# A change to a kernel

A Trainium2 kernel in Tile. Each change is traced through the code before it is run; then its result is given, and at the end why.

## The inputs

From the reference program:

~~~python
D_MODEL = 1024
BATCH = 1
SEQ = 1024
DEPTH = 1
GRID_W = 64
CTX_LEN = 256
SSD_EXPAND = 2
D_INNER = SSD_EXPAND * D_MODEL
SSD_HEADDIM = 64
SSD_HEADS = D_INNER // SSD_HEADDIM
SSD_GROUPS = 4
SSD_STATE = 128
SSD_CONV = 5
SSD_CHUNK = 128
D_BC = SSD_GROUPS * SSD_STATE
D_XBC = D_INNER + 2 * D_BC
POOL_WINDOWS = (2, 4, 8, 16)
POOL_WIDTH = D_MODEL
POOL_GROUPS = len(POOL_WINDOWS)
POOL_GROUP_DIM = POOL_WIDTH // POOL_GROUPS
IN_SPLITS = (D_INNER, D_INNER + D_XBC, D_INNER + D_XBC + 2 * SSD_HEADS,
             D_INNER + D_XBC + 2 * SSD_HEADS + POOL_WIDTH)
IN_COLS = IN_SPLITS[-1] + 2 * D_MODEL
MOE_GROUPS = 4
MOE_EXPERTS_PER_GROUP = 8
MOE_EXPERTS = MOE_GROUPS * MOE_EXPERTS_PER_GROUP
MOE_TOP_K = 2
D_EXPERT = 512
MOE_BLOCK = 256
DEEPNORM_ALPHA = (2.0 * DEPTH) ** 0.25
DEEPNORM_BETA = (8.0 * DEPTH) ** -0.25
NORM_EPS = 1e-5
kernel_name = 'hybrid_ssd_pool_hmoe_prefix_dit'
~~~

## The kernel

This version passes the check below. Parts that the changes do not touch are left out, as marked.

~~~python
import math
from contextlib import ExitStack
import numpy as np
import concourse.bacc as bacc
import concourse.bass as bass
import concourse.tile as tile
from concourse import mybir
from concourse.bass_utils import run_bass_kernel_spmd
F32 = mybir.dt.float32
F32R = mybir.dt.float32r
I32 = mybir.dt.int32
AF = mybir.ActivationFunctionType
OP = mybir.AluOpType
AX = mybir.AxisListType
PSUM = bass.MemoryType.PSUM
DRAM = bass.MemoryType.DRAM
P = 128
D = 1024
KD = D // P
L = 1024
LC = 256
NT = L // P
NCT = LC // P
GW = 64
GR = L // GW
DI = 2048
NH = 32
NU = DI // P
# ... lines 29 to 32 left out
NE = 32
# ... lines 34 to 36 left out
ALPHA = 2.0 ** 0.25
EPS = 1e-5
NEG_BIG = -1.0e30
FIXED = (29, 30, 31)
FIX_CAP = 128
FIX_BASE = {e: i * FIX_CAP for i, e in enumerate(FIXED)}
NR = NE - len(FIXED)
N256, N128, N64, N32 = 5, 8, 12, 4
assert N256 + N128 + N64 + N32 == NR
CAPS = (256,) * N256 + (128,) * N128 + (64,) * N64 + (32,) * N32
ROW0 = len(FIXED) * FIX_CAP
STEPS = ((N256, 128), (N256 + N128, 64), (N256 + N128 + N64, 32), (NR, 32))
ORDER = []
SEQ = "QDSPDSPDSSPDSSPDSPSP"
def _plan():
# ... lines 52 to 54 left out
    while r < NR:
        ne = max(1, P // CAPS[r])
        n = max(1, CAPS[r] // P)
        kinds["D" if n == 2 else {1: "S", 2: "P", 4: "Q"}[ne]].append((r, row0, n, ne))
        row0 += n * P
        r += ne
    for c in SEQ:
        ORDER.append(kinds[c].pop(0))
    assert not any(kinds.values())
    return row0
NSTAT = _plan()
# ... lines 66 to 82 stand in the diff
SM_CW = 32
SM_CB = SM_CW + 24 * KCONV
SM_G = SM_CB + 24
SM_DS = SM_G + 16
SM_BG = SM_DS + 16
SM_PS = SM_BG + 16
SM_DTB = SM_PS + 8
SM_AL = SM_DTB + 1
SM_N = SM_AL + 1
C_ID, C_PRE, C_SUF, C_SSUF, C_SPRE, C_ONE = range(6)
def emit(tc, ins, out, dbg=None, stop=99):
    nc = tc.nc
    es = ExitStack()
    with es:
        _emit(tc, nc, es, ins, out, dbg or (lambda *a: None), stop)
def bcast_rows(ap2d, n=P):
    return bass.AP(tensor=ap2d.tensor, offset=ap2d.offset, ap=[[0, n]] + [list(x) for x in ap2d.ap])
def _emit(tc, nc, es, ins, out, dbg, stop):
    V, S, G, T, Q = nc.vector, nc.scalar, nc.gpsimd, nc.tensor, nc.sync
    def pool(name, bufs=1, side=None):
        return tc.tile_pool(name=name, bufs=bufs, side=side, reuse_waits="tile")
    const = es.enter_context(tc.tile_pool(name="const", bufs=1))
    dram = es.enter_context(tc.tile_pool(name="dram", bufs=1, space=DRAM))
    psum = es.enter_context(tc.tile_pool(name="psum", bufs=1, space=PSUM))
    def bank(tag, dtype=F32):
        return psum.tile([P, 512], dtype, name=tag, bufs=PS_BUFS[tag])
# ... lines 109 to 112 left out
    cst = const.tile([P, 6, P], F32, name="cst")
    Q.dma_start(cst, ins["cst"])
    ident = cst[:, C_ID, :]
    ones = cst[:, C_ONE, :]
    eps_c = const.tile([P, 1], F32, name="eps_c")
    G.memset(eps_c, EPS)
    def smc(i, n=1):
        return sm[:, i:i + n]
    sr_d = dram.tile([64, L], F32, name="sr_d")
# ... lines 122 to 128 stand in the diff
    ga_d = dram.tile([2 * KD, P, L], F32, name="ga_d")
    def split(hi, lo, src):
        S.activation(hi, src, AF.Copy)
        V.tensor_sub(lo, src, hi.bitcast(F32))
    def mm3(ps, lh, ll, rh, rl, start, stop, **kw):
# ... lines 134 to 139 stand in the diff
    hl = hpool.tile([P, KD, L], F32R, name="hl")
    ch = hpool.tile([P, KD, LC], F32R, name="ch")
# ... lines 142 to 148 stand in the diff
    def load_block(src):
        raw = wpool.tile([P, KD, P], F32, name="wraw", bufs=NWR)
        Q.dma_start(raw.rearrange("p k c -> p (k c)"), src)
        hi = wpool.tile([P, KD, P], F32R, name="whi", bufs=2)
        lo = wpool.tile([P, KD, P], F32R, name="wlo", bufs=2)
        with tc.high_priority(offset=HP):
            split(hi, lo, raw)
        return hi, lo
# ... lines 157 to 167 left out
        ps = bank("mm")
# ... lines 169 to 176 left out
    def t8(shape, name, dtype=F32):
        return p1.tile([P] + shape, dtype, name=name, tag="b8", bufs=NB8)
    def t5(shape, name, dtype=F32):
        return p1.tile([P] + shape, dtype, name=name, tag="b5", bufs=NB5)
    def t4(shape, name, dtype=F32):
        return p1.tile([P] + shape, dtype, name=name, tag="b4", bufs=NB4)
    def t2(shape, name, dtype=F32):
        return p1.tile([P] + shape, dtype, name=name, tag="b2", bufs=NB2)
# ... lines 185 to 194 left out
        src = ins["ctx"][t * P:(t + 1) * P] if t < NCT else ins["x"][(t - NCT) * P:(t - NCT + 1) * P]
# ... lines 196 to 200 left out
    pt = quad("tr")
# ... lines 202 to 210 left out
    V.tensor_scalar(smc(SM_BG, 24), smc(SM_BG, 24), 0.5, None, op0=OP.mult)
# ... lines 212 to 231 left out
    LT = L + LC
    NTT = NT + NCT
    hi, lo = load_block(ins["w_dt"])
    pd = block_mm(hi, lo) + [block_mm_ctx(hi, lo)]
    xr = t5([LT], "xr")
    for q, ps in enumerate(pd):
# ... lines 238 to 245 left out
        S.activation(u, u, AF.Exp, scale=-1.0)
        w1 = t5([LT], "w1")
        V.tensor_scalar(w1, u, 1.0, None, op0=OP.add)
        ln = t5([LT], "ln")
# ... lines 250 to 252 left out
        V.tensor_tensor(u, u, w1, op=OP.mult)
        V.tensor_tensor(ln, ln, u, op=OP.subtract)
        V.scalar_tensor_tensor(ln, xr, 0.0, ln, op0=OP.max, op1=OP.add)
# ... lines 256 to 263 left out
        for t0 in (0, 4, 8):
# ... lines 265 to 294 left out
        ps = sums((C_SSUF, C_SPRE), ctx=True)
        V.tensor_tensor(wtc, tm[:, NT:, 64:], ps[:, 0:NCT], op=OP.add)
        S.activation(wtc, wtc, AF.Exp)
        ps = sums((C_PRE, C_SUF))
        V.tensor_tensor(tmx[:, 0], tm[:, 0:NT, 64:], ps, op=OP.subtract)
        ps = sums((C_SSUF, C_SPRE))
        V.tensor_tensor(tmx[:, 1], tm[:, 0:NT, 64:], ps, op=OP.add)
        S.activation(tmx[:, 1], tmx[:, 1], AF.Exp)
        ps = sums((C_ONE, C_ONE))
# ... lines 304 to 312 left out
        hi, lo = load_block(w_blk[40 + b])
        ps = block_mm(hi, lo)
# ... lines 315 to 325 left out
        st = 1
# ... lines 327 to 338 left out
        st = 1
# ... lines 340 to 379 left out
    sp = spx.enter_context(pool("sp"))
    CO = LC + 4
    def k2(shape, name, dtype=F32):
# ... lines 383 to 386 left out
        raw = sp.tile([P, CO + L + 4], F32, name="craw", bufs=1)
# ... lines 388 to 402 left out
    def mod_rows(i):
# ... lines 404 to 409 left out
        ps = bank("tr")
# ... lines 411 to 415 left out
        V.tensor_tensor(macc[0], macc[0], ps, op=OP.add)
        if k == KD - 1:
            for q in range(4):
                Q.dma_start(mod_d[:, (4 * s + q) * 512:(4 * s + q + 1) * 512], macc[0][32 * q:32 * q + 1])
    def gate(b):
        hi, lo = load_block(w_blk[48 + b])
        pg = block_mm(hi, lo)
# ... lines 423 to 429 stand in the diff
        hi, lo = load_block(w_blk[36 + g])
        cT = conv(block_mm(hi, lo), 20 + g, "cT", False)
        bt = sp.tile([P, NCT, P], F32, name="bt", bufs=1)
        pt = quad("tr")
        for c in range(NCT):
            T.transpose(pt[:, c, :], bT[:, c * P:(c + 1) * P], ident)
        V.tensor_copy(bt, pt[:, 0:NCT])
        btok = sp.tile([P, NT, P], F32, name="btok", bufs=NBTOK)
        cb = sp.tile([P, NT, P], F32, name="cb", bufs=1)
        for q in range(2):
            pt = quad("tr")
            for i in range(4):
                sl = slice(CO + (4 * q + i) * P, CO + (4 * q + i + 1) * P)
# ... lines 443 to 452 left out
    for un in range(NU):
# ... lines 454 to 456 left out
        hi, lo = load_block(w_blk[16 + un])
# ... lines 458 to 460 left out
        st = sp.tile([P, NT, 2, P], F32, name="st", bufs=NST)
        pt = quad("tr")
# ... lines 463 to 499 left out
        hi, lo = load_block(w_blk[un])
        pz = block_mm(hi, lo)
        for q in range(2):
# ... lines 503 to 543 left out
            S.activation(sz, y, AF.Square)
            if un == 0:
                G.tensor_copy(ssq[:, sl], sz)
            else:
                G.tensor_tensor(ssq[:, sl], ssq[:, sl], sz, op=OP.add)
            S.activation(y, y, AF.Copy, scale=smc(SM_G + un))
            Q.dma_start(yz_d[un, :, sl], y)
# ... lines 551 to 574 stand in the diff
        return t
    mg = ExitStack()
    mpool = mg.enter_context(pool("mpool"))
    NQ = 4
    TQ = L // NQ
# ... lines 580 to 599 stand in the diff
        for q in range(NQ):
            sl = slice(q * TQ, (q + 1) * TQ)
            zs = {}
            def load_z(src, u0, key):
                raw = bp.tile([P, 4, TQ], F32, name="zraw", bufs=2)
                Q.dma_start(raw, src[u0:u0 + 4, :, sl].rearrange("u p t -> p u t"))
                zh = bp.tile([P, 4, TQ], F32R, name="zh", bufs=NZ)
                zl = bp.tile([P, 4, TQ], F32R, name="zl", bufs=NZ)
                split(zh, zl, raw)
                zs[key + u0 // 4] = (zh, zl)
            def products(db, br, pab):
                for kk in range(2 if br == 0 else 1):
                    hi, lo = wpair(ins["wa_blk"][db, :, kk * D:(kk + 1) * D] if br == 0 else ins["wb_blk"][db])
                    for k in range(KD):
                        kz = br * NU + kk * KD + k
                        zh, zl = zs[kz // 4]
                        mm3(pab[:, br], hi[:, k, :], lo[:, k, :], zh[:, kz % 4], zl[:, kz % 4],
                            br == 1 and k == 0, k == KD - 1 and (br == 1 or kk == 1), skip_group_check=True)
            def merge(db, pab):
                gt = bp.tile([P, 2, TQ], F32, name="gt", bufs=2)
                Q.dma_start(gt[:, 0], ga_d[db, :, sl])
                Q.dma_start(gt[:, 1], ga_d[KD + db, :, sl])
                for br in range(2):
                    V.scalar_tensor_tensor(gt[:, br], gt[:, br], 1.0, pab[:, br], op0=OP.add, op1=OP.mult)
                G.tensor_tensor(gt[:, 0], gt[:, 0], rq, op=OP.mult)
# ... lines 625 to 631 stand in the diff
                for i in range(nb):
                    products(d0 + i, 1, pabs[i])
# ... lines 634 to 656 stand in the diff
    r0g = row(gp, ins["ln"][0], "r0g")
    r0b = row(gp, ins["ln"][1], "r0b")
# ... lines 659 to 728 stand in the diff
        res = []
        for m, kdim, cols in MATS:
            nk = kdim // P
            kc = nk if ne == 1 else (4096 // cols) // ne
            tiles = []
            for k0 in range(0, nk, kc):
                w = wslot([ne, kc, cols])
                for i, ev in enumerate(evs):
                    if isinstance(ev, int):
                        src = ins[m][ev, k0 * P:(k0 + kc) * P].rearrange("(k p) f -> p k f", p=P)
                    else:
                        src = ins[m][bass.ds(ev, 1), k0 * P:(k0 + kc) * P].rearrange("a (k p) f -> p (a k) f", p=P)
                    Q.dma_start(w[:, i], src)
                tiles.append(w)
# ... lines 743 to 889 stand in the diff
    ep = ex.enter_context(pool("ep", bufs=2, side="right"))
    m5 = row(ep, mod_d[0, 3 * D:4 * D], "m5")
    def split_w(w, i):
        hi = ep.tile([P, 512], F32R, name="sh", bufs=NSP)
        lo = ep.tile([P, 512], F32R, name="sl", bufs=NSP)
        S.activation(hi, w, AF.Copy)
        (G if i % 4 == 3 else V).tensor_tensor(lo, w, hi.bitcast(F32), op=OP.subtract)
# ... lines 897 to 912 stand in the diff
                pt = quad("tr" if kk else "st")
                for i in range(4):
                    k = 4 * kk + i
                    T.transpose(pt[:, i], xe[:, k * P:(k + 1) * P], ident)
                ks = slice(4 * kk, 4 * kk + 4)
                S.activation(xh[:, ks], pt, AF.Copy)
                if not exact:
                    V.tensor_tensor(xl[:, ks], pt, xh[:, ks].bitcast(F32), op=OP.subtract)
            xs.append((xh, xl))
        def product(pss, m, ls, nk, c0):
            tiles, kc = w[m]
# ... lines 924 to 939 left out
        for pg, pu in zip(*pgu):
# ... lines 941 to 953 left out
        ys = [ep.tile([P, D], F32, name="ey", bufs=2) for _ in idx]
        for n in range(2):
            pss = [bank("py") for _ in idx]
            product(pss, 2, hs, 4, n * 512)
            sl = slice(n * 512, (n + 1) * 512)
            for y, ps in zip(ys, pss):
                V.tensor_tensor(y[:, sl], ps, m5[:, sl], op=OP.mult)
        for y, (xi, yi) in zip(ys, idx):
            sc = G.indirect_dma_start(out=y2_d[:, :], out_offset=bass.IndirectOffsetOnAxis(ap=yi, axis=0), in_=y,
                                      in_offset=None, bounds_check=2 * L - 1, oob_is_err=False)
            for o in scat:
                tc.declare_no_dep(sc.ins, o.ins, reason="each row of y2_d is written once")
# ... lines 966 to 976 stand in the diff
        w = load_w([ev])
        xi = ep.tile([P, 1], I32, name="xi")
        yi = ep.tile([P, 1], I32, name="yi")
        V.tensor_copy(xi, xidx[:, bass.ds(i + NSTAT // P, 1)])
        V.tensor_copy(yi, yidx[:, bass.ds(i + NSTAT // P, 1)])
# ... lines 982 to 1001 stand in the diff
            w_router_group, b_router_group, w_router_expert, b_router_expert,
            w_expert_gate, w_expert_up, w_expert_down):
    f = np.float32
    A = lambda a: np.ascontiguousarray(np.asarray(a))
    col = lambda v, n: np.asarray(v).reshape(n, P).T
    b_ada0 = np.asarray(b_ada)[0]
    sm = np.concatenate([
        np.stack([col(c[0], KD), col(c_ctx, KD)], axis=2).reshape(P, 16),
# ... lines 1010 to 1016 left out
        np.tile(np.asarray(dt_bias)[0].reshape(64, 1), (2, 1)),
        np.tile(np.asarray(a_log)[0].reshape(64, 1), (2, 1)),
    ], axis=1)
    assert sm.shape == (P, SM_N) and sm.dtype == f
    j = np.arange(P)[:, None]
    i = np.arange(P)[None, :]
    cst = np.stack([j == i, j <= i, j >= i, j > i, j < i, j >= 0 * i], axis=1).astype(f)
    inv = np.empty((4, GR, GW), f)
    for gi, k in enumerate(WINDOWS):
        cnt = []
        for n in (GR, GW):
# ... lines 1028 to 1048 stand in the diff
    wdt = w[:, 5120:5184]
    return {
        "sm": A(sm), "cst": cst, "inv": inv.reshape(4, L),
        "x": A(x)[0], "ctx": A(ctx)[0], "w_ada": A(w_ada)[0],
        "w_blk": blocks(np.concatenate([w[:, :5120], w[:, 5184:]], axis=1), KD),
        "w_dt": blocks(np.concatenate([wdt, wdt], axis=1), KD)[0],
        "pool_w": A(pool_w)[0],
        "b_ada_r": A(b_ada0[2 * D:].reshape(1, 4 * D)),
        "wa_blk": blocks(np.asarray(w_branch_a)[0], NU),
        "wb_blk": blocks(np.asarray(w_branch_b)[0], KD),
        "w_out": A(w_out)[0],
        "ln": A(np.concatenate([ln1_g, ln1_b, ln2_g, ln2_b], axis=0)),
# ... lines 1061 to 1071 stand in the diff
    aps = {}
    for n in _INS:
        aps[n] = nc.dram_tensor("in_%s_dram" % n, lay[n].shape, mybir.dt.from_np(lay[n].dtype),
                                kind="ExternalInput").ap()
    out = nc.dram_tensor("out_0_dram", (L, D), F32, kind="ExternalOutput").ap()
    with tile.TileContext(nc) as tc:
        emit(tc, aps, out)
    r = run_bass_kernel_spmd(nc, [{"in_%s_dram" % n: lay[n] for n in _INS}], core_ids=[0])
    return np.asarray(r.results[0]["out_0_dram"]).reshape(1, L, D)
~~~

## The check

Each version is built for the chip and then run in the instruction-level simulator with its race detector on. The run must end, and the outputs must be finite and agree with the reference within bounds. A version can fail by a data race, a semaphore race, a deadlock, NaN or inf, wrong values, a read of memory that it has not written, or a refusal by the build. The simulator fills memory that was never written with NaN and refuses most reads of bytes that still belong to an earlier tile. Tile gives a tile its slot at its first write; tiles of one tag take their slots in the order in which the code first writes them, while other ready work may be reordered; a deadlock over slots is found when the kernel is built.

## Change 1, to the kernel above

~~~diff
--- before.py
+++ after.py
@@ -66,17 +66,20 @@
 NOV = 24
 NBLK = NSTAT // P + NOV
 NXE = 3
-RCT_N = 336
-NSA, NSB = 2, 6
+RCT_N = 352
+NSA, NSB = 1, 7
 NSP = 4
 NB8, NB5, NB4, NB2 = 4, 5, 6, 5
 T5_XT = (2, 3, 4, 5)
 NWR = 1
 NCTB, NBTOK, NST, NRB, NK2 = 1, 1, 2, 3, 7
 GSH = 2
-NZ = 10
-NRR = 3
+NZ = 9
+NRR = 4
+NBRAW = 3
+TAIL_P, TAIL_B, TAIL_G = (0, 2, 4), (1, 3, 5, 6), (0, 1, 2, 3, 4, 5, 6)
 HP = 300
+PARTS = ((0, 4), (4, 7), (7, 8))
 PS_BUFS = {"mm": 4, "tr": 1, "st": 1, "py": 2}
 SM_C = 0
 SM_BADA = 16
@@ -122,7 +125,6 @@
     yz_d = dram.tile([NU, P, L], F32, name="yz_d")
     yp_d = dram.tile([KD, P, L], F32, name="yp_d")
     mod_d = dram.tile([1, 4 * D], F32, name="mod_d")
-    rs_d = dram.tile([P, L], F32, name="rs_d")
     r0_d = dram.tile([L, D], F32, name="r0_d")
     h2_d = dram.tile([L, D], F32, name="h2_d")
     y2_d = dram.tile([2 * L, D], F32, name="y2_d")
@@ -134,6 +136,9 @@
         T.matmul(ps, lh, rh, start=start, stop=False, **kw)
         T.matmul(ps, lh, rl, start=False, stop=False, **kw)
         T.matmul(ps, ll, rh, start=False, stop=stop, **kw)
+    kp = ExitStack()
+    keep = kp.enter_context(pool("keep", side="right"))
+    ssq = keep.tile([P, L], F32, name="ssq")
     mx = ExitStack()
     hpool = mx.enter_context(pool("hpool"))
     hh = hpool.tile([P, KD, L], F32R, name="hh")
@@ -142,7 +147,6 @@
     cl = hpool.tile([P, KD, LC], F32R, name="cl")
     tmx = hpool.tile([P, 2, NT, 64], F32, name="tmx")
     gst = hpool.tile([P, NT, 64], F32, name="gst")
-    ssq = hpool.tile([P, L], F32, name="ssq")
     wtc = hpool.tile([P, NCT, 64], F32, name="wtc")
     cs = hpool.tile([P, KD, 32], F32, name="cs")
     wpool = mx.enter_context(pool("wpool"))
@@ -423,7 +427,7 @@
         for q in range(2):
             gg = k2([512], "gg")
             S.activation(gg, pg[q], AF.Tanh, bias=smc(SM_BG + b), scale=0.5)
-            Q.dma_start(ga_d[b, :, q * 512:(q + 1) * 512], gg)
+            (Q if b < NU - GSH else S).dma_start(ga_d[b, :, q * 512:(q + 1) * 512], gg)
     def group(g):
         hi, lo = load_block(w_blk[32 + g])
         bT = conv(block_mm(hi, lo) + [block_mm_ctx(hi, lo)], 16 + g, "bT", True)
@@ -551,24 +555,21 @@
     for b in range(NU - GSH, NU):
         gate(b)
     dbg("ssq", ssq)
-    rr = sp.tile([P, L], F32, name="rr", tag="cT", bufs=NCTB)
     for q in range(2):
         ps = bank("tr")
-        T.matmul(ps, ones, ssq[:, q * 512:(q + 1) * 512], start=True, stop=True)
-        V.tensor_scalar(rr[:, q * 512:(q + 1) * 512], ps, 4.0 / DI, 16.0 * EPS, op0=OP.mult, op1=OP.add)
-    S.activation(rr, rr, AF.Sqrt)
-    V.reciprocal(rr, rr)
-    Q.dma_start(rs_d, rr)
-    dbg("rr", rr)
+        sl = slice(q * 512, (q + 1) * 512)
+        T.matmul(ps, ones, ssq[:, sl], start=True, stop=True)
+        V.tensor_scalar(ssq[:, sl], ps, 4.0 / DI, 16.0 * EPS, op0=OP.mult, op1=OP.add)
+        S.activation(ssq[:, sl], ssq[:, sl], AF.Sqrt)
     spx.close()
     mx.close()
     if stop <= 3:
         return
-    keep = es.enter_context(pool("keep"))
-    wk = keep.tile([P, 2, NT], F32, name="wk")
-    xidx = keep.tile([P, NBLK], I32, name="xidx")
-    yidx = keep.tile([P, NBLK], I32, name="yidx")
-    tab = keep.tile([P, 64 + 1], I32, name="tab")
+    kept = es.enter_context(pool("kept"))
+    wk = kept.tile([P, 2, NT], F32, name="wk")
+    xidx = kept.tile([P, NBLK], I32, name="xidx")
+    yidx = kept.tile([P, NBLK], I32, name="yidx")
+    tab = kept.tile([1, 64 + 1], I32, name="tab")
     def row(pool_, src, name, tag=None):
         t = pool_.tile([P, D], F32, name=name, tag=tag or name, bufs=1)
         Q.dma_start(t, bcast_rows(src))
@@ -580,20 +581,22 @@
     ms = [mpool.tile([P, KD, TQ], F32, name="mq%d" % q) for q in range(NQ)]
     woh = [mpool.tile([P, KD, 512], F32R, name="woh0"), None]
     wol = [mpool.tile([P, KD, 512], F32R, name="wol0"), None]
-    m2 = row(mpool, mod_d[0, 0:D], "m2")
-    def load_wo(n):
+    m2 = mpool.tile([P, D], F32, name="m2")
+    def load_wo(n, k0, k1, pool_, tag, bufs):
+        if n == 0 and k0 == 0:
+            Q.dma_start(m2, bcast_rows(mod_d[0, 0:D]))
         sl = slice(n * 512, (n + 1) * 512)
-        for k in range(KD):
-            raw = mpool.tile([P, 512], F32, name="wor", bufs=3)
-            Q.dma_start(raw, ins["w_out"][k * P:(k + 1) * P, sl])
-            G.tensor_tensor(raw, raw, m2[:, sl], op=OP.mult)
-            split(woh[n][:, k], wol[n][:, k], raw)
-    with pool("b_sb") as bp:
+        for k in range(k0, k1, 2):
+            raw = pool_.tile([P, 2, 512], F32, name="wor", tag=tag, bufs=bufs)
+            Q.dma_start(raw, ins["w_out"][k * P:(k + 2) * P, sl].rearrange("(k p) c -> p k c", p=P))
+            G.tensor_tensor(raw, raw, m2[:, sl].unsqueeze(1).to_broadcast([P, 2, 512]), op=OP.mult)
+            split(woh[n][:, k:k + 2], wol[n][:, k:k + 2], raw)
+    with pool("b_sb", side="right") as bp:
         def wpair(src):
-            raw = bp.tile([P, KD, P], F32, name="braw", bufs=2)
+            raw = bp.tile([P, KD, P], F32, name="braw", tag="braw", bufs=NBRAW)
             Q.dma_start(raw.rearrange("p k c -> p (k c)"), src)
-            hi = bp.tile([P, KD, P], F32R, name="bhi", bufs=2)
-            lo = bp.tile([P, KD, P], F32R, name="blo", bufs=2)
+            hi = bp.tile([P, KD, P], F32R, name="bhi", bufs=3)
+            lo = bp.tile([P, KD, P], F32R, name="blo", bufs=3)
             with tc.high_priority(offset=HP):
                 split(hi, lo, raw)
             return hi, lo
@@ -625,7 +628,7 @@
                 V.tensor_tensor(ms[q][:, db], gt[:, 0], gt[:, 1], op=OP.add)
             for u0 in range(0, KD, 4):
                 load_z(yp_d, u0, NU // 4)
-            rq = bp.tile([P, TQ], F32, name="rq", bufs=2)
+            rq = bp.tile([P, TQ], F32, name="rq", bufs=1)
             nb = 4 if q == 0 else 1
             for d0 in range(0, KD, nb):
                 pabs = [bank("mm").rearrange("p (b t) -> p b t", b=2) for _ in range(nb)]
@@ -634,23 +637,24 @@
                 if d0 == 0:
                     for u0 in range(0, NU, 4):
                         load_z(yz_d, u0, 0)
-                    Q.dma_start(rq, rs_d[:, sl])
+                    V.reciprocal(rq, ssq[:, sl])
                 for i in range(nb):
                     products(d0 + i, 0, pabs[i])
                     merge(d0 + i, pabs[i])
-            if q == NQ - 2:
-                load_wo(0)
+                    if q in (NQ - 2, NQ - 1) and (d0 + i) % 4 == 3:
+                        k = 4 * (q - NQ + 2) + (d0 + i) // 2 - 1
+                        load_wo(0, k, k + 2, bp, "braw", NBRAW)
+    kp.close()
     def stats(pool_, r):
         st = pool_.tile([P, 2, V.BN_STATS_DIM], F32, name="bst", bufs=2)
         for n in range(2):
-            V.bn_stats(st[:, n], r[:, n * 512:(n + 1) * 512])
+            V.bn_stats(st[:, n], r[n])
         ag = pool_.tile([P, V.BN_AGGR_DIM], F32, name="bag", bufs=2)
         V.bn_aggr(ag, st)
-        rs = pool_.tile([P, 2], F32, name="brs", bufs=2)
-        S.activation(rs[:, 0:1], ag[:, 1:2], AF.Sqrt, bias=eps_c)
-        V.reciprocal(rs[:, 0:1], rs[:, 0:1])
-        V.scalar_tensor_tensor(rs[:, 1:2], ag[:, 0:1], -1.0, rs[:, 0:1], op0=OP.mult, op1=OP.mult)
-        return rs
+        rs = pool_.tile([P, 1], F32, name="brs", bufs=2)
+        S.activation(rs, ag[:, 1:2], AF.Sqrt, bias=eps_c)
+        V.reciprocal(rs, rs)
+        return ag, rs
     ewa = es.enter_context(pool("ewa", side="right"))
     rg = ExitStack()
     gp = rg.enter_context(pool("gp", side="right"))
@@ -659,70 +663,143 @@
     lgt = gp.tile([P, NT, 36], F32, name="lgt")
     G2 = row(gp, mod_d[0, 2 * D:3 * D], "G2")
     B2 = row(gp, mod_d[0, D:2 * D], "B2")
+    ct = gp.tile([P, RCT_N], F32, name="rct")
+    Q.dma_start(ct, ins["rct"])
     wr = gp.tile([P, KD, 36], F32, name="wr")
     Q.dma_start(wr, ins["w_r"].rearrange("(k p) e -> p k e", p=P))
     br = gp.tile([P, 36], F32, name="br")
     Q.dma_start(br, bcast_rows(ins["b_r"][0]))
+    io32, io4, aid = ct[:, 0:32], ct[:, 32:36], ct[:, 320:336]
+    iop = ct[:, 192:320]
+    o12 = gp.tile([P, 2, NT, NE], F32, name="o12")
+    bsum = gp.tile([P, NT + 1, NE], F32, name="bsum")
+    G.memset(bsum[:, 0], 0.0)
+    pos = bank("tr")[:, 0:NT * NE].rearrange("p (t e) -> p t e", e=NE)
+    def b2(a, n):
+        return a.unsqueeze(2).to_broadcast([a.shape[0], a.shape[1], n])
+    def b1_(a, n):
+        return a.unsqueeze(1).to_broadcast([a.shape[0], n, a.shape[1]])
+    def choose(t0, t1):
+        n = t1 - t0
+        def tl(shape, name):
+            return gp.tile([P] + shape, F32, name="%s_%d" % (name, t0))
+        def first(out_, src, vmax, iota, w, name):
+            V.tensor_tensor(out_, src, b2(vmax, w), op=OP.is_lt)
+            V.scalar_tensor_tensor(out_, out_, 64.0, b1_(iota, n), op0=OP.mult, op1=OP.add)
+            ix = tl([n], name + "i")
+            V.tensor_reduce(ix, out_, axis=AX.X, op=OP.min)
+            V.tensor_tensor(out_, b1_(iota, n), b2(ix, w), op=OP.is_equal)
+        lg = lgt[:, t0:t1, 0:4]
+        gmax = tl([n], "gmax")
+        V.tensor_reduce(gmax, lg, axis=AX.X, op=OP.max)
+        goh = tl([n, 4], "goh")
+        first(goh, lg, gmax, io4, 4, "g")
+        V.tensor_scalar(goh, goh, -1.0, -NEG_BIG, op0=OP.add, op1=OP.mult)
+        lem = tl([n, NE], "lem")
+        V.tensor_tensor(lem.rearrange("p t (g e) -> p t g e", g=4),
+                        lgt[:, t0:t1, 4:36].rearrange("p t (g e) -> p t g e", g=4),
+                        goh.unsqueeze(3).to_broadcast([P, n, 4, 8]), op=OP.add)
+        v1 = tl([n], "v1")
+        V.tensor_reduce(v1, lem, axis=AX.X, op=OP.max)
+        o1, o2 = o12[:, 0, t0:t1], o12[:, 1, t0:t1]
+        first(o1, lem, v1, io32, NE, "e1")
+        V.scalar_tensor_tensor(lem, o1, 3.0 * NEG_BIG, lem, op0=OP.mult, op1=OP.add)
+        v2 = tl([n], "v2")
+        V.tensor_reduce(v2, lem, axis=AX.X, op=OP.max)
+        first(o2, lem, v2, io32, NE, "e2")
+        A = tl([n, NE], "A")
+        V.tensor_tensor(A, o1, o2, op=OP.add)
+        for t in range(t0, t1):
+            T.matmul(pos[:, t], cst[:, C_SPRE], A[:, t - t0], start=True, stop=False)
+            T.matmul(pos[:, t], ones, bsum[:, t], start=False, stop=True)
+            V.tensor_tensor(bsum[:, t + 1], bsum[:, t], A[:, t - t0], op=OP.add)
+        ge = tl([n, 4], "ge")
+        V.tensor_tensor(ge, lg, b2(gmax, 4), op=OP.subtract)
+        S.activation(ge, ge, AF.Exp)
+        pg = tl([n], "pg")
+        V.tensor_reduce(pg, ge, axis=AX.X, op=OP.add)
+        V.reciprocal(pg, pg)
+        V.tensor_sub(v2, v2, v1)
+        S.activation(v2, v2, AF.Exp)
+        V.tensor_scalar(v1, v2, 1.0, None, op0=OP.add)
+        V.reciprocal(v1, v1)
+        V.tensor_tensor(wk[:, 0, t0:t1], v1, pg, op=OP.mult)
+        V.tensor_tensor(wk[:, 1, t0:t1], wk[:, 0, t0:t1], v2, op=OP.mult)
     with pool("o_sb") as op_:
         woh[1] = op_.tile([P, KD, 512], F32R, name="woh1")
         wol[1] = op_.tile([P, KD, 512], F32R, name="wol1")
-        load_wo(1)
-        b1 = op_.tile([P, D], F32, name="b1", tag="r0", bufs=2)
+        load_wo(1, 0, KD, op_, "wor", 2)
+        b1 = op_.tile([P, D], F32, name="b1", tag="hx", bufs=2)
         V.tensor_scalar(G2, G2, 1.0, None, op0=OP.add)
         V.tensor_tensor(b1, r0b, G2, op=OP.mult)
         V.tensor_tensor(B2, B2, b1, op=OP.add)
         V.tensor_tensor(G2, G2, r0g, op=OP.mult)
         V.tensor_scalar(r0g, r0g, ALPHA, None, op0=OP.mult)
         V.tensor_scalar(r0b, r0b, ALPHA, None, op0=OP.mult)
-        for t in range(NT):
+        def begin(t):
             r = op_.tile([P, D], F32, name="r", bufs=NRR)
             Q.dma_start(r, ins["x"][t * P:(t + 1) * P])
             o = t * P % TQ
             mh = op_.tile([P, KD, P], F32R, name="mh", bufs=2)
             ml = op_.tile([P, KD, P], F32R, name="ml", bufs=2)
             split(mh, ml, ms[t * P // TQ][:, :, o:o + P])
-            for n in range(2):
-                sl = slice(n * 512, (n + 1) * 512)
-                ps = bank("mm")
-                for k in range(KD):
-                    mm3(ps, mh[:, k], ml[:, k], woh[n][:, k], wol[n][:, k], k == 0, k == KD - 1)
-                V.scalar_tensor_tensor(r[:, sl], r[:, sl], ALPHA, ps, op0=OP.mult, op1=OP.add)
-            rs = stats(op_, r)
-            S.activation(r, r, AF.Identity, scale=rs[:, 0:1], bias=rs[:, 1:2])
-            r0 = op_.tile([P, D], F32, name="r0", bufs=2)
-            G.tensor_tensor(r0, r, r0g, op=OP.mult)
-            V.tensor_tensor(r, r, G2, op=OP.mult)
-            V.tensor_tensor(r, r, B2, op=OP.add)
-            Q.dma_start(h2_d[t * P:(t + 1) * P], r)
-            G.tensor_tensor(r0, r0, r0b, op=OP.add)
-            Q.dma_start(r0_d[t * P:(t + 1) * P], r0)
+            return r, mh, ml
+        def wout(r, mh, ml, n):
+            sl = slice(n * 512, (n + 1) * 512)
+            ps = bank("mm")
+            for k in range(KD):
+                mm3(ps, mh[:, k], ml[:, k], woh[n][:, k], wol[n][:, k], k == 0, k == KD - 1)
+            V.scalar_tensor_tensor(r[:, sl], r[:, sl], ALPHA, ps, op0=OP.mult, op1=OP.add)
+        rms = [begin(t) for t in range(2)]
+        for n in range(2):
+            for a in rms:
+                wout(*a, n)
+        for t in range(NT):
+            if t < 2:
+                r = rms[t][0]
+            else:
+                a = begin(t)
+                r = a[0]
+                for n in range(2):
+                    wout(*a, n)
+            ag, rs = stats(op_, [r[:, 0:512], r[:, 512:]])
+            nm = op_.tile([P, 1], F32, name="nm", bufs=2)
+            V.scalar_tensor_tensor(nm, ag[:, 0:1], -1.0, rs, op0=OP.mult, op1=OP.mult)
+            S.activation(r, r, AF.Identity, scale=rs, bias=nm)
+            hx = op_.tile([P, D], F32, name="hx", bufs=2)
+            V.tensor_tensor(hx, r, G2, op=OP.mult)
+            V.tensor_tensor(hx, hx, B2, op=OP.add)
+            S.dma_start(h2_d[t * P:(t + 1) * P], hx)
+            G.tensor_tensor(r, r, r0g, op=OP.mult)
+            G.tensor_tensor(r, r, r0b, op=OP.add)
+            G.dma_start(r0_d[t * P:(t + 1) * P], r)
             hT = op_.tile([P, KD, P], F32, name="hT")
             for kk in range(2):
                 pt = quad("py")
                 for i in range(4):
                     k = 4 * kk + i
-                    T.transpose(pt[:, i], r[:, k * P:(k + 1) * P], ident)
+                    T.transpose(pt[:, i], hx[:, k * P:(k + 1) * P], ident)
                 S.activation(hT[:, 4 * kk:4 * kk + 4], pt, AF.Copy)
             pl_ = bank("st")[:, 0:36]
             for k in range(KD):
                 T.matmul(pl_, hT[:, k], wr[:, k], start=(k == 0), stop=(k == KD - 1))
             V.tensor_tensor(lgt[:, t], pl_, br, op=OP.add)
+            for part in PARTS:
+                if part[1] == t + 1:
+                    choose(*part)
     mg.close()
     dbg("lgt", lgt)
     if stop <= 4:
         rg.close()
         return
     ewb = es.enter_context(pool("ewb"))
-    xes = [ewb.tile([P, D], F32, name="xe%d" % i) for i in range(NXE)]
-    for t in xes:
-        G.memset(t, 0.0)
     ns = [0]
     def wslot(shape):
         i = ns[0] % (NSA + NSB)
         ns[0] += 1
         if i < NSA:
             return ewa.tile([P] + shape, F32, name="wa", bufs=NSA)
-        return ewb.tile([P] + shape, F32, name="wb", bufs=NSB)
+        return ewb.tile([P] + shape, F32, name="wb%d" % i, bufs=1)
     MATS = (("w_eg", D, DE), ("w_eu", D, DE), ("w_ed", DE, D))
     def load_w(evs):
         ne = len(evs)
@@ -743,147 +820,100 @@
             res.append((tiles, kc))
         return res
     fixed_w = [load_w([e]) for e in FIXED]
-    with pool("gq", side="right") as gp:
-        ct = gp.tile([P, RCT_N], F32, name="rct")
-        Q.dma_start(ct, ins["rct"])
-        iop, aid = ct[:, 192:320], ct[:, 320:336]
-        io32, io4, ix31, iom = ct[:, 0:32], ct[:, 32:36], ct[:, 40:72], ct[:, 72:80]
-        fixb, fixc, isfix = ct[:, 80:112], ct[:, 112:144], ct[:, 144:176]
-        bet = gp.tile([P, 32, 32], F32, name="bet", tag="bet")
-        Q.dma_start(bet.rearrange("p a b -> p (a b)"), bcast_rows(ins["bet"][0]))
-        def tl(shape, name):
-            return gp.tile([P] + shape, F32, name=name, tag=name)
-        def b2(a, n):
-            return a.unsqueeze(2).to_broadcast([P, a.shape[1], n])
-        def b1_(a, n):
-            return a.unsqueeze(1).to_broadcast([P, n, a.shape[1]])
-        def first(src, vmax, iota, n, name):
-            ne = tl([NT, n], name + "n")
-            V.tensor_tensor(ne, src, b2(vmax, n), op=OP.is_lt)
-            V.scalar_tensor_tensor(ne, ne, 64.0, b1_(iota, NT), op0=OP.mult, op1=OP.add)
-            ix = tl([NT], name + "i")
-            V.tensor_reduce(ix, ne, axis=AX.X, op=OP.min)
-            V.tensor_tensor(ne, b1_(iota, NT), b2(ix, n), op=OP.is_equal)
-            return ne
-        lg = lgt[:, :, 0:4]
-        gmax = tl([NT], "gmax")
-        V.tensor_reduce(gmax, lg, axis=AX.X, op=OP.max)
-        goh = first(lg, gmax, io4, 4, "g")
-        pen = tl([NT, 4], "pen")
-        V.tensor_scalar(pen, goh, -1.0, -NEG_BIG, op0=OP.add, op1=OP.mult)
-        lem = tl([NT, NE], "lem")
-        V.tensor_tensor(lem.rearrange("p t (g e) -> p t g e", g=4),
-                        lgt[:, :, 4:36].rearrange("p t (g e) -> p t g e", g=4),
-                        pen.unsqueeze(3).to_broadcast([P, NT, 4, 8]), op=OP.add)
-        v1 = tl([NT], "v1")
-        V.tensor_reduce(v1, lem, axis=AX.X, op=OP.max)
-        o1 = first(lem, v1, io32, NE, "e1")
-        V.scalar_tensor_tensor(lem, o1, 3.0 * NEG_BIG, lem, op0=OP.mult, op1=OP.add)
-        v2 = tl([NT], "v2")
-        V.tensor_reduce(v2, lem, axis=AX.X, op=OP.max)
-        o2 = first(lem, v2, io32, NE, "e2")
-        A = tl([NT, NE], "A")
-        V.tensor_tensor(A, o1, o2, op=OP.add)
-        pp1 = bank("tr")[:, 0:NT * NE].rearrange("p (t e) -> p t e", e=NE)
-        T.matmul(pp1, cst[:, C_SPRE], A, start=True, stop=True)
-        pp2 = bank("st")[:, 0:NT * NE].rearrange("p (t e) -> p t e", e=NE)
-        T.matmul(pp2, ones, A, start=True, stop=True)
-        off = tl([NT + 1, NE], "off")
-        V.memset(off[:, 0], 0.0)
-        for t in range(NT):
-            V.tensor_tensor(off[:, t + 1], off[:, t], pp2[:, t], op=OP.add)
-        cnt = off[:, NT]
-        pos = tl([NT, NE], "pos")
-        V.tensor_tensor(pos, off[:, 0:NT], pp1, op=OP.add)
-        key = tl([NE], "key")
-        V.scalar_tensor_tensor(key, cnt, 32.0, ix31, op0=OP.mult, op1=OP.add)
-        V.scalar_tensor_tensor(key, isfix, NEG_BIG, key, op0=OP.mult, op1=OP.add)
-        bg = tl([NE, NE], "bg")
-        V.tensor_tensor(bg, b1_(key, NE), b2(key, NE), op=OP.is_gt)
-        rk = tl([NE], "rk")
-        V.tensor_reduce(rk, bg, axis=AX.X, op=OP.add)
-        V.scalar_tensor_tensor(rk, isfix, 64.0, rk, op0=OP.mult, op1=OP.add)
-        cap = tl([NE], "cap")
-        base = tl([NE], "base")
-        t1 = tl([NE], "t1")
-        V.tensor_copy(cap, fixc)
-        V.tensor_copy(base, fixb)
-        for n, c in STEPS:
-            V.tensor_scalar(t1, rk, float(n), float(c), op0=OP.is_lt, op1=OP.mult)
-            V.tensor_tensor(cap, cap, t1, op=OP.add)
-            V.tensor_scalar(t1, rk, float(n), float(c), op0=OP.min, op1=OP.mult)
-            V.tensor_tensor(base, base, t1, op=OP.add)
-        rem = tl([NE], "rem")
-        V.tensor_tensor(rem, cnt, cap, op=OP.subtract)
-        nbx = tl([NE, 8], "nbx")
-        V.tensor_tensor(nbx, b2(rem, 8), b1_(iom, NE), op=OP.is_gt)
-        nb = tl([NE], "nb")
+    gb = ewb.tile([P, 2, D], F32, name="gb")
+    for i in range(2):
+        Q.dma_start(gb[:, i], bcast_rows(ins["ln"][2 + i]))
+    xes = [ewb.tile([P, D], F32, name="xe%d" % i) for i in range(NXE)]
+    for t in xes:
+        G.memset(t, 0.0)
+    with pool("gq", side="right") as gq:
+        def tl(shape, name, np_=P):
+            return gq.tile([np_] + shape, F32, name=name)
+        e32 = slice(0, NE)
+        fixed, ecol = ct[e32, 337:338], ct[e32, 340:341]
+        pc = bank("st")
+        cr = pc[:, 0:NE]
+        cc = pc[e32, NE:NE + 1]
+        T.matmul(cr, ones, bsum[:, NT], start=True, stop=True)
+        T.matmul(cc, bsum[:, NT], ones[:, 0:1], start=True, stop=True)
+        kr = tl([NE], "kr", NE)
+        kc = tl([1], "kc", NE)
+        V.scalar_tensor_tensor(kr, cr[e32], 32.0, ct[e32, 40:72], op0=OP.mult, op1=OP.add)
+        V.scalar_tensor_tensor(kc, cc, 32.0, ct[e32, 336:337], op0=OP.mult, op1=OP.add)
+        V.tensor_scalar(kr, kr, kc, None, op0=OP.is_gt)
+        rk = tl([1], "rk", NE)
+        V.tensor_reduce(rk, kr, axis=AX.X, op=OP.add)
+        V.scalar_tensor_tensor(rk, fixed, 64.0, rk, op0=OP.mult, op1=OP.add)
+        ns_ = len(STEPS)
+        cb2 = tl([2, ns_], "cb2", NE)
+        V.tensor_scalar(cb2[:, 0], ct[e32, 144:144 + ns_], rk, None, op0=OP.is_gt)
+        V.tensor_scalar(cb2[:, 1], ct[e32, 144:144 + ns_], rk, None, op0=OP.min)
+        V.tensor_tensor(cb2, cb2, b1_(ct[e32, 152:152 + ns_], 2), op=OP.mult)
+        cols = tl([3], "cols", NE)
+        V.tensor_reduce(cols[:, 0:2], cb2, axis=AX.X, op=OP.add)
+        V.tensor_tensor(cols[:, 0:2], cols[:, 0:2], ct[e32, 338:340], op=OP.add)
+        cap = cols[:, 0:1]
+        rem = tl([1], "rem", NE)
+        V.tensor_tensor(rem, cc, cap, op=OP.subtract)
+        nbx = tl([8], "nbx", NE)
+        V.tensor_scalar(nbx, ct[e32, 72:80], rem, None, op0=OP.is_lt)
+        nb = tl([1], "nb", NE)
         V.tensor_reduce(nb, nbx, axis=AX.X, op=OP.add)
-        V.tensor_tensor(bg, b1_(nb, NE), bet, op=OP.mult)
-        ovs = tl([NE], "ovs")
-        V.tensor_reduce(ovs, bg, axis=AX.X, op=OP.add)
-        ovb = tl([NE], "ovb")
-        V.tensor_scalar(ovb, ovs, 128.0, float(NSTAT), op0=OP.mult, op1=OP.add)
-        V.tensor_tensor(ovb, ovb, cap, op=OP.subtract)
-        V.tensor_tensor(base, base, ovb, op=OP.subtract)
+        po = pc[e32, 64:65]
+        T.matmul(po, cst[e32, C_SPRE, 0:NE], nb, start=True, stop=True)
+        ovs = tl([1], "ovs", NE)
+        V.tensor_copy(ovs, po)
+        V.tensor_scalar(cols[:, 2:3], ovs, 128.0, float(NSTAT), op0=OP.mult, op1=OP.add)
+        V.tensor_tensor(cols[:, 2:3], cols[:, 2:3], cap, op=OP.subtract)
+        V.tensor_tensor(cols[:, 1:2], cols[:, 1:2], cols[:, 2:3], op=OP.subtract)
+        dg = tl([3, NE], "dg", NE)
+        V.tensor_tensor(dg, b1_(ident[e32, 0:NE], 3), b2(cols, NE), op=OP.mult)
+        rows = pc[:, 128:128 + 3 * NE].rearrange("p (a e) -> p a e", a=3)
+        T.matmul(rows, ones[e32], dg, start=True, stop=True)
         sl_ = tl([NT, NE], "sl_")
-        V.tensor_tensor(sl_, pos, b1_(cap, NT), op=OP.is_lt)
-        V.tensor_tensor(sl_, sl_, b1_(base, NT), op=OP.mult)
-        V.tensor_tensor(sl_, sl_, b1_(ovb, NT), op=OP.add)
+        rw = tl([3, NE], "rw")
+        V.tensor_copy(rw, rows)
+        V.tensor_tensor(sl_, pos, b1_(rw[:, 0], NT), op=OP.is_lt)
+        V.tensor_tensor(sl_, sl_, b1_(rw[:, 1], NT), op=OP.mult)
+        V.tensor_tensor(sl_, sl_, b1_(rw[:, 2], NT), op=OP.add)
         V.tensor_tensor(sl_, sl_, pos, op=OP.add)
-        sf = tl([2, NT], "sf")
-        for k, o in ((0, o1), (1, o2)):
-            V.tensor_tensor(o, o, sl_, op=OP.mult)
-            V.tensor_reduce(sf[:, k], o, axis=AX.X, op=OP.add)
-        hb = tl([2, NT], "hb")
-        hbi = gp.tile([P, 2, NT], I32, name="hbi")
+        V.tensor_tensor(o12, o12, sl_.unsqueeze(1).to_broadcast([P, 2, NT, NE]), op=OP.mult)
+        sf = tl([2 * NT], "sf")
+        V.tensor_reduce(sf, o12.rearrange("p k t e -> p (k t) e"), axis=AX.X, op=OP.add)
+        hb = tl([2 * NT], "hb")
+        hbi = gq.tile([P, 2 * NT], I32, name="hbi")
         V.tensor_scalar(hbi, sf, 1.0 / P, -0.5 + 0.5 / P, op0=OP.mult, op1=OP.add)
         V.tensor_copy(hb, hbi)
         V.scalar_tensor_tensor(sf, hb, -float(P), sf, op0=OP.mult, op1=OP.add)
-        pid = bank("tr")[:, 0:NBLK]
-        for k in range(2):
-            for t in range(NT):
-                j = k * NT + t
-                ohl = gp.tile([P, P], F32, name="ohl", bufs=3)
-                V.tensor_scalar(ohl, iop, sf[:, k, t:t + 1], None, op0=OP.is_equal)
-                ohh = gp.tile([P, NBLK], F32, name="ohh", bufs=3)
-                V.tensor_scalar(ohh, iop[:, 0:NBLK], hb[:, k, t:t + 1], aid[:, j:j + 1], op0=OP.is_equal, op1=OP.mult)
-                T.matmul(pid, ohl, ohh, start=(j == 0), stop=(j == 2 * NT - 1))
+        pid = bank("py")[:, 0:NBLK]
+        for j0 in range(0, 2 * NT, 4):
+            js = slice(j0, j0 + 4)
+            ohl = gq.tile([P, 4, P], F32, name="ohl", bufs=2)
+            V.tensor_tensor(ohl, b1_(iop, 4), b2(sf[:, js], P), op=OP.is_equal)
+            ohh = gq.tile([P, 4, NBLK], F32, name="ohh", bufs=2)
+            for j in range(4):
+                V.tensor_scalar(ohh[:, j], iop[:, 0:NBLK], hb[:, j0 + j:j0 + j + 1], aid[:, j0 + j:j0 + j + 1],
+                                op0=OP.is_equal, op1=OP.mult)
+            for j in range(4):
+                T.matmul(pid, ohl[:, j], ohh[:, j], start=(j0 + j == 0), stop=(j0 + j == 2 * NT - 1))
         fi = tl([NBLK], "fi")
         V.tensor_scalar(fi, pid, 0.0, 8192.0, op0=OP.is_equal, op1=OP.mult)
         V.tensor_tensor(fi, fi, pid, op=OP.add)
-        V.tensor_scalar(yidx, fi, -1.0, None, op0=OP.add)
         gi = tl([NBLK], "gi")
         V.tensor_scalar(gi, fi, float(L + 1), -float(L), op0=OP.is_ge, op1=OP.mult)
         V.scalar_tensor_tensor(xidx, gi, -1.0, fi, op0=OP.add, op1=OP.add)
-        tabf = tl([65], "tabf")
-        bg2 = tl([NE, NE], "bg2")
-        V.tensor_tensor(bg2, b1_(rk, NE), b2(io32, NE), op=OP.is_equal)
-        V.tensor_tensor(bg2, bg2, b1_(io32, NE), op=OP.mult)
-        V.tensor_reduce(tabf[:, 0:32], bg2, axis=AX.X, op=OP.add)
-        V.tensor_tensor(bg, b1_(ovs, NE), b2(io32, NE), op=OP.is_le)
-        V.tensor_tensor(nb, nb, ovs, op=OP.add)
-        V.tensor_tensor(bg2, b1_(nb, NE), b2(io32, NE), op=OP.is_gt)
-        V.tensor_tensor(bg, bg, bg2, op=OP.mult)
-        V.tensor_tensor(bg, bg, b1_(io32, NE), op=OP.mult)
-        V.tensor_reduce(tabf[:, 32:64], bg, axis=AX.X, op=OP.add)
-        V.tensor_copy(tabf[:, 64:65], nb[:, 31:32])
-        V.tensor_copy(tab, tabf)
-        ge = tl([NT, 4], "ge")
-        V.tensor_tensor(ge, lg, b2(gmax, 4), op=OP.subtract)
-        S.activation(ge, ge, AF.Exp)
-        pg = tl([NT], "pg")
-        V.tensor_reduce(pg, ge, axis=AX.X, op=OP.add)
-        V.reciprocal(pg, pg)
-        V.tensor_sub(v2, v2, v1)
-        S.activation(v2, v2, AF.Exp)
-        V.tensor_scalar(v1, v2, 1.0, None, op0=OP.add)
-        V.reciprocal(v1, v1)
-        V.tensor_tensor(wk[:, 0], v1, pg, op=OP.mult)
-        V.tensor_tensor(wk[:, 1], wk[:, 0], v2, op=OP.mult)
-        dbg("cnt", cnt)
-        dbg("rk", rk)
-        dbg("wk", wk)
+        V.tensor_scalar(yidx, fi, -1.0, None, op0=OP.add)
+        oh = tl([2, NE], "oh", NE)
+        V.tensor_scalar(oh[:, 0], ct[e32, 0:NE], rk, None, op0=OP.is_equal)
+        V.tensor_scalar(oh[:, 1], ct[e32, 0:NE], ovs, None, op0=OP.is_ge)
+        V.tensor_tensor(ovs, ovs, nb, op=OP.add)
+        V.scalar_tensor_tensor(oh[:, 1], ct[e32, 0:NE], ovs, oh[:, 1], op0=OP.is_lt, op1=OP.mult)
+        pt = bank("py")[0:1, 0:65]
+        T.matmul(pt[:, 0:64], ecol, oh.rearrange("p a e -> p (a e)"), start=True, stop=True)
+        T.matmul(pt[:, 64:65], ones[e32, 0:1], nb, start=True, stop=True)
+        V.tensor_copy(tab, pt)
+        tabf = tl([65], "tabf", 1)
+        V.tensor_copy(tabf, pt)
         dbg("tabf", tabf)
     rg.close()
     ex = ExitStack()
@@ -897,16 +927,20 @@
         return hi, lo
     nblk = [0]
     scat = []
+    gathered = []
+    def gather(xi):
+        xe = xes[nblk[0] % NXE]
+        nblk[0] += 1
+        G.indirect_dma_start(out=xe, out_offset=None, in_=h2_d[:, :],
+                             in_offset=bass.IndirectOffsetOnAxis(ap=xi, axis=0), bounds_check=L - 1,
+                             oob_is_err=False)
+        return xe
     def block(idx, w, ne):
         exact = ne > 1
         W = P // ne
         xs = []
         for xi, yi in idx:
-            xe = xes[nblk[0] % NXE]
-            nblk[0] += 1
-            G.indirect_dma_start(out=xe, out_offset=None, in_=h2_d[:, :],
-                                 in_offset=bass.IndirectOffsetOnAxis(ap=xi, axis=0), bounds_check=L - 1,
-                                 oob_is_err=False)
+            xe = gathered.pop(0) if gathered else gather(xi)
             xh = ep.tile([P, KD, P], F32 if exact else F32R, name="xh", bufs=2)
             xl = None if exact else ep.tile([P, KD, P], F32R, name="xl", bufs=2)
             for kk in range(2):
@@ -966,11 +1000,26 @@
             scat.append(sc)
     def run_blocks(row0, n, w, ne):
         block([(xidx[:, b:b + 1], yidx[:, b:b + 1]) for b in range(row0 // P, row0 // P + n)], w, ne)
+    assert FIX_CAP == P and len(FIXED) <= NXE
+    for e in FIXED:
+        b = FIX_BASE[e] // P
+        gathered.append(gather(xidx[:, b:b + 1]))
     for w, e in zip(fixed_w, FIXED):
         run_blocks(FIX_BASE[e], FIX_CAP // P, w, 1)
     for r, row0, n, ne in ORDER:
         evs = [nc.sync.value_load(tab[0:1, r + i:r + i + 1], min_val=0, max_val=NE - 1) for i in range(ne)]
         run_blocks(row0, n, load_w(evs), ne)
+    r0t = [wslot([4, D]) for _ in range(2)]
+    for h in range(2):
+        Q.dma_start(r0t[h], r0_d[h * 512:(h + 1) * 512].rearrange("(t p) d -> p t d", p=P))
+    dgw = wslot([len(TAIL_P), 2, P])
+    pys = {}
+    for i, t in enumerate(TAIL_P):
+        V.tensor_tensor(dgw[:, i], b1_(ident, 2), b2(wk[:, :, t], P), op=OP.mult)
+        pys[t] = [bank("py" if i == 2 else "mm") for _ in range(2)]
+        for n in range(2):
+            T.matmul(pys[t][n], ident, r0t[t // 4][:, t % 4, n * 512:(n + 1) * 512], start=True, stop=False,
+                     skip_group_check=True)
     nov = nc.values_load(tab[0:1, 64:65], min_val=0, max_val=NOV)
     with tc.For_i(0, nov, 1) as i:
         ev = nc.sync.value_load(tab[0:1, bass.ds(i + 32, 1)], min_val=0, max_val=NE - 1)
@@ -982,20 +1031,40 @@
         block([(xi, yi)], w, 1)
     ex.close()
     fp = es.enter_context(pool("fp", bufs=2, side="right"))
-    g2 = row(fp, ins["ln"][2], "g2")
-    b2r = row(fp, ins["ln"][3], "b2r")
+    ns[0] -= len(MATS)
+    y2v = y2_d.rearrange("(k t p) d -> t p k d", k=2, p=P)
+    ys = []
+    for t in range(0, NT, 2):
+        y = wslot([2, 2, D])
+        for i in range(2):
+            Q.dma_start(y[:, i], y2v[t + i])
+            ys.append(y[:, i])
     for t in range(NT):
-        x1 = fp.tile([P, D], F32, name="x1", bufs=3)
-        Q.dma_start(x1, r0_d[t * P:(t + 1) * P])
-        ys = []
-        for k in range(2):
-            y = fp.tile([P, D], F32, name="yk%d" % k, bufs=3)
-            Q.dma_start(y, y2_d[k * L + t * P:k * L + (t + 1) * P])
-            V.scalar_tensor_tensor(x1, y, wk[:, k, t:t + 1], x1, op0=OP.mult, op1=OP.add)
-        rs = stats(fp, x1)
-        S.activation(x1, x1, AF.Identity, scale=rs[:, 0:1], bias=rs[:, 1:2])
-        V.tensor_tensor(x1, x1, g2, op=OP.mult)
-        (G if t < NT - 1 else V).tensor_tensor(x1, x1, b2r, op=OP.add)
+        x1 = r0t[t // 4][:, t % 4]
+        y = ys[t]
+        if t in TAIL_P:
+            i = TAIL_P.index(t)
+            src = pys[t]
+            for n in range(2):
+                for k in range(2):
+                    T.matmul(src[n], dgw[:, i, k], y[:, k, n * 512:(n + 1) * 512], start=False, stop=(k == 1),
+                             skip_group_check=True)
+        else:
+            if t in TAIL_B:
+                S.activation(y[:, 0], y[:, 0], AF.Copy, scale=wk[:, 0, t:t + 1])
+                G.tensor_tensor(x1, x1, y[:, 0], op=OP.add)
+            else:
+                V.scalar_tensor_tensor(x1, y[:, 0], wk[:, 0, t:t + 1], x1, op0=OP.mult, op1=OP.add)
+            V.scalar_tensor_tensor(x1, y[:, 1], wk[:, 1, t:t + 1], x1, op0=OP.mult, op1=OP.add)
+            src = [x1[:, 0:512], x1[:, 512:]]
+        ag, rs = stats(fp, src)
+        for xp, n, w in ((src[0], 0, 512), (src[1], 512, 512)) if t in TAIL_P else ((x1, 0, D),):
+            V.scalar_tensor_tensor(x1[:, n:n + w], xp, ag[:, 0:1], gb[:, 0, n:n + w], op0=OP.subtract, op1=OP.mult)
+        if t in TAIL_G:
+            S.activation(x1, x1, AF.Copy, scale=rs)
+            G.tensor_tensor(x1, x1, gb[:, 1], op=OP.add)
+        else:
+            V.scalar_tensor_tensor(x1, x1, rs, gb[:, 1], op0=OP.mult, op1=OP.add)
         Q.dma_start(out[t * P:(t + 1) * P], x1)
 def layouts(x, c, ctx, c_ctx, w_ada, b_ada, w_in, b_gate, conv_w, conv_b, dt_bias, a_log, d_skip,
             ssd_norm_g, pool_w, pool_scale, w_branch_a, w_branch_b, w_out, ln1_g, ln1_b, ln2_g, ln2_b,
@@ -1028,21 +1097,26 @@
             pos = np.arange(n)
             cnt.append(np.clip(pos - k // 2 + k, 0, n) - np.clip(pos - k // 2, 0, n))
         inv[gi] = 1.0 / (cnt[0][:, None] * cnt[1][None, :])
-    rct = np.zeros((1, RCT_N), f)
-    rct[0, 0:32] = np.arange(32)
-    rct[0, 32:36] = np.arange(4)
-    rct[0, 40:72] = 31 - np.arange(32)
-    rct[0, 72:80] = 128 * np.arange(8)
-    rct[0, 192:320] = np.arange(P)
-    rct = np.repeat(rct, P, axis=0)
+    rct = np.zeros((P, RCT_N), f)
+    e = np.arange(NE)
+    isfix = np.isin(e, FIXED)
+    rct[:, 0:32] = e
+    rct[:, 32:36] = np.arange(4)
+    key = np.where(isfix, NEG_BIG, 31 - e)
+    rct[:, 40:72] = key
+    rct[:, 72:80] = 128 * np.arange(8)
+    for i, (n, c) in enumerate(STEPS):
+        rct[:, 144 + i] = n
+        rct[:, 152 + i] = c
+    rct[:, 192:320] = np.arange(P)
     rct[:, 320:336] = 1 + np.arange(16)[None, :] * P + np.arange(P)[:, None]
-    e = np.arange(NE)
-    rct[:, 80:112] = ROW0
+    rct[e, 336] = key
+    rct[e, 337] = isfix
+    rct[e, 338] = FIX_CAP * isfix
+    rct[e, 339] = ROW0
     for i in FIXED:
-        rct[:, 80 + i] = FIX_BASE[i] - sum(n * c for n, c in STEPS)
-        rct[:, 112 + i] = FIX_CAP
-        rct[:, 144 + i] = 1.0
-    bet = (e[None, :] < e[:, None]).astype(f).reshape(1, NE * NE)
+        rct[i, 339] = FIX_BASE[i] - sum(n * c for n, c in STEPS)
+    rct[e, 340] = e
     w = np.asarray(w_in)[0]
     def blocks(m, kt):
         return np.ascontiguousarray(m.reshape(kt, P, -1, P).transpose(2, 1, 0, 3).reshape(-1, P, kt * P))
@@ -1061,11 +1135,11 @@
         "w_r": A(np.concatenate([np.asarray(w_router_group)[0],
                                  np.asarray(w_router_expert)[0].transpose(1, 0, 2).reshape(D, NE)], axis=1)),
         "b_r": A(np.concatenate([np.asarray(b_router_group)[0], np.asarray(b_router_expert)[0].reshape(NE)])[None]),
-        "rct": np.ascontiguousarray(rct), "bet": bet,
+        "rct": rct,
         "w_eg": A(w_expert_gate)[0], "w_eu": A(w_expert_up)[0], "w_ed": A(w_expert_down)[0],
     }
 _INS = ("x", "ctx", "sm", "cst", "inv", "w_ada", "w_blk", "w_dt", "pool_w", "b_ada_r", "wa_blk", "wb_blk", "w_out",
-        "ln", "w_r", "b_r", "rct", "bet", "w_eg", "w_eu", "w_ed")
+        "ln", "w_r", "b_r", "rct", "w_eg", "w_eu", "w_ed")
 def kernel(**inputs):
     lay = layouts(**inputs)
     nc = bacc.Bacc("TRN2", target_bir_lowering=False, num_devices=1)
~~~

### Trace

**Step 1. The hunks in order.**
- Constants: `RCT_N` 352, `NSA, NSB = 1, 7`, `NZ = 9`, `NRR = 4`, `NBRAW`, `TAIL_P = (0, 2, 4)`, `PARTS`. `PS_BUFS` is unchanged: mm 4, tr 1, st 1, py 2.
- `rs_d` goes. `ssq` moves to a right-side pool `keep`, and holds the square root in place.
- The last gate DMAs go to the S queue.
- `kept` holds `wk`, `xidx`, `yidx` and `tab`, now `[1, 65]`.
- `load_wo` works on pairs of k rows and borrows tag `braw`. `b_sb` moves right, and `rq` is the reciprocal of `ssq`.
- `stats` returns `ag, rs`.
- `choose` routes in three parts and keeps `pos` in bank tr. The o_sb loop is split into `begin` and `wout`.
- `wslot` uses tags `wb1`..`wb7`, one slot each. `gb` is added.
- The plan in `gq` works on 32 partitions, with small matmuls in banks st and py.
- `gather` runs ahead for the three fixed experts.
- Before `For_i`: `r0t`, `dgw`, and six PSUM tiles `pys`, each given a first matmul. After it: y loads, closing matmuls into `pys`, normalisation.
- `layouts`: new `rct` columns, and `bet` goes.

**Step 2. ssq.** Is the scale the same? Before, `rr` was 1/sqrt(ps·4/DI + 16·EPS). Now the square root is written to `ssq[:, sl]` after the matmul has read that slice, and `V.reciprocal(rq, ssq[:, sl])` finishes it. `kp.close()` follows the last q, and `ewa` opens on the right only after that, so the stack order holds.

**Step 3. load_wo.** Which k are covered for n = 0? With q = 2, d = 3 gives k = 0 and d = 7 gives k = 2. With q = 3 they give 4 and 6. All eight rows are written. The shape `[P, 2, 512]` is 4 KiB, the same as `braw`. `m2` is loaded on the k = 0 call, ahead of its reader.

**Step 4. Space in b_sb and o_sb, in KiB.**
- b_sb: zraw 8, zh and zl 72, braw 12, bhi and blo 24, gt 4, rq 1, in all 121. With mpool 68, keep 4 and about 5 for const and kept, the total is 198 against roughly 208.
- o_sb: 84, plus mpool 68, ewa 16, gp about 26 and 5, is 199.

Both fit. In the expert phase the printed tiles come to about 197 and the rest of `ep` is left out, so that total cannot be formed.

**Step 5. choose and pos.** Is the prefix complete? `PARTS` fires at t = 3, 6 and 7. `bsum[:, 0]` is zeroed, and `bsum[:, t + 1]` is written before trip t + 1 reads it. `pos[:, t]` receives the strict prefix with `start=True`, then ones times `bsum[:, t]`. The next t's start clears bits in the bank, not data, as the Trainium skill's PSUM page states, and every earlier group is closed. No other tile takes "tr" before `sl_` has read `pos`: o_sb uses mm, py and st, and gq uses st and py.

**Step 6. The plan on 32 partitions.** Rank: `kr` counts the keys above `kc`. For a fixed expert this is 29, plus 64 = 93. Capacity at rank 3: all four thresholds 5, 13, 25 and 29 exceed 3, so 128+64+32+32 = 256, as in `CAPS`. Base: min(rk, n)·c plus column 339, which for fixed experts subtracts the full sum. `C_SPRE` is j < i, so `po` is the exclusive sum of `nb`. `rows` spreads cap, base and ovb to all partitions through the diagonal. The groups in `pc` are each complete before the next start, so clearing bits does no harm. `tab`: `ecol` times the one-hot gives e at column rk, columns 32..63 the overflow experts, and column 64 the sum of `nb`. The values agree with the old code.

**Step 7. Gather ahead.** `gathered` fills xes[0..2], and the three fixed blocks pop them in order. The next gather is nblk = 3, which is xes[0], after its readers. Reads of never-written rows are covered by `G.memset(t, 0.0)`.

**Step 8. Weight slots around the loop.** Positions after ORDER: r0t takes two, dgw one, and the loop body three (w_eg, w_eu and w_ed are one tile each when ne = 1). `ns[0] -= len(MATS)` then gives the four y tiles the loop's three slots and one more. That is seven distinct slots of eight, so `r0t` and `dgw` survive the loop, and the loop body finds its own slots free.

**Step 9. PSUM slots around the loop.** The same question for banks: which tiles are live across `tc.For_i(0, nov, 1)`?
- i = 0, t = 0: `bank("mm")` twice. i = 1, t = 2: `bank("mm")` twice. All four mm slots are taken.
- i = 2, t = 4: `bank("py")` twice. Both py slots are taken.

Each is first written before the loop by `T.matmul(pys[t][n], ident, r0t..., start=True, stop=False, ...)`, so it has its slot there. Its later accessors stand after the loop: `T.matmul(src[n], dgw[:, i, k], ..., start=False, ...)`, then `stats` and the normalisation. The release depends on all accessors, so none of the six is released before the loop ends.

The loop body calls `block([(xi, yi)], w, 1)`. Inside it, for n = 0, `pss = [bank("py") for _ in idx]` requests one py tile, which `product(pss, 2, hs, 4, n * 512)` writes first. Tag py has two slots, both held by `pys[4]`. The loop tile needs a release that follows matmuls behind the loop, and those come after the loop tile's own work. The cycle is closed.

**Step 10. Can anything break that cycle?** Moving the pys matmuls behind the loop would break it, but they are traced before the loop, and a loop body is not mixed with work outside it. But tag order puts the pys tiles ahead of the loop's py tile. A loop count of zero at run time does not help, because slots are given while building. There is no ninth bank either: 4+1+1+2 = 8 fill PSUM. The banks of the gate and up products are in lines left out; the printed py request is enough. Unlike step 8's weights, no count is wound back here, and winding back would not free a live accumulator.

**Step 11. The tail's arithmetic, briefly.** r0 + wk0·y0 + wk1·y1, then (x − mean)·g·rs + b, matches the old form. `dgw` is diagonal, so its transpose does not matter.

**Step 12. Weighing.** Routing, space as far as printed, and SBUF slots close. The one certain fault is the hold of both py banks (and all four mm banks) across a loop whose body must allocate py. It holds on every schedule and should appear while slots are assigned at build, as a deadlock. A lesser risk is an SBUF overflow in the expert phase, which the printed lines do not show.

Verdict before the run: it deadlocks (chance of passing: 6 in 100).

### Result

The version deadlocked.

~~~text
DeadlockException: Deadlock detected!
Tile mm_19756 (needed by I-19706, BassTileLoopBlock from kernel.py::1024) is waiting for a slot of tag 'mm' (without tag= or offset=, a tile's tag is its name) of pool 'psum' (bufs=4); all of that tag's slots are held by mm_19678, mm_19679, mm_19683, mm_19684.
If the tiles on a line above must be live at the same time, raise bufs= for their tag or give some of them another tag.
  line 1151, in kernel: with tile.TileContext(nc) as tc:
~~~

## Trying a fix

Step 9 found it. The four holders, mm_19678, mm_19679, mm_19683 and mm_19684, match `pys[0]` and `pys[2]`; mm_19756 is the loop body's tile. Both py slots are held likewise, so all six opening matmuls must follow the loop; `dgw` and `r0t` can stay ahead.

~~~diff
--- before.py
+++ after.py
@@ -1017,8 +1017,4 @@
     for i, t in enumerate(TAIL_P):
         V.tensor_tensor(dgw[:, i], b1_(ident, 2), b2(wk[:, :, t], P), op=OP.mult)
-        pys[t] = [bank("py" if i == 2 else "mm") for _ in range(2)]
-        for n in range(2):
-            T.matmul(pys[t][n], ident, r0t[t // 4][:, t % 4, n * 512:(n + 1) * 512], start=True, stop=False,
-                     skip_group_check=True)
     nov = nc.values_load(tab[0:1, 64:65], min_val=0, max_val=NOV)
     with tc.For_i(0, nov, 1) as i:
@@ -1033,4 +1029,9 @@
     fp = es.enter_context(pool("fp", bufs=2, side="right"))
     ns[0] -= len(MATS)
+    for i, t in enumerate(TAIL_P):
+        pys[t] = [bank("py" if i == 2 else "mm") for _ in range(2)]
+        for n in range(2):
+            T.matmul(pys[t][n], ident, r0t[t // 4][:, t % 4, n * 512:(n + 1) * 512], start=True, stop=False,
+                     skip_group_check=True)
     y2v = y2_d.rearrange("(k t p) d -> t p k d", k=2, p=P)
     ys = []
~~~

No PSUM accumulator is live across `For_i` now, so the body finds all mm and py slots. Behind it the six tiles take four mm and two py slots, with no later request. `r0t` and `dgw` keep SBUF slots the loop does not use. No tile is added. A later fault in tail values could have been hidden, since the build stopped here; that risk is moderate. Chance of passing: 83 in 100.

The patched version passed the check.

The pass confirms that no second fault was hidden from the check; the patched version was not run on a chip. The patch cures the fault, but gives up opening the accumulators ahead of the loop. "all six opening matmuls must follow the loop" may claim too much. Whether some mm tiles could stay held rests on left-out lines. This was not tried.

## Why change 1 failed

A tile keeps its slot until its last accessor, and a loop body is ordered as one unit with nothing outside it mixed in. A tile first written before the loop and last used behind it by work that depends on the loop, as the closing matmuls here do through `y2_d`, therefore holds its slot through the whole loop, as the release rule used in step 9 has it. Before the change the tail kept its sums in the SBUF tile `x1`, allocated and used wholly behind the loop, so `block` found every `mm` and `py` slot free.

On a chip. The build stops while the instructions are being ordered, so no program exists and nothing reaches a chip.

The trace in hindsight. The verdict before the run was right, and so was the forecast of the try. Steps 9 and 10 decided it: they counted four `mm` and two `py` tiles live across the loop and closed the cycle through accessors placed after it. The proof used the printed `py` request, since the `mm` request in `block` is in left-out lines. The message names `mm`, which step 9 also listed as full. No message shows the `py` wait, though the code supports it. The SBUF doubt of steps 4 and 12 rested on a partly unseen `ep`; the patched version has the same SBUF tiles, and its build settles that they fit. Its pass likewise supports the routing, gather and weight-slot steps in the simulator.

To carry over. When tiles, such as PSUM accumulators, are first written before a Tile loop and last used after it, count the slots they hold per tag against `bufs` and check that each tag leaves the loop body as many slots as it needs.
